# A change to a kernel

A Trainium2 kernel in raw Bass. Each change is traced through the code before it is run; then its result is given, and at the end why.

## The inputs

From the reference program:

~~~python
D_MODEL = 1024
BATCH = 1
SEQ = 256
DEPTH = 2
GRID_W = 64
CTX_LEN = 256
N_MIXERS = 4
HEAD_DIM = 64
ATTN_SCALE = HEAD_DIM ** -0.5
ROPE_THETA = 10000.0
NORM_EPS = 1e-6
Q_BLOCK = 128
N_MOD = 6
DA_HEADS = D_MODEL // (2 * HEAD_DIM)
NA_HEADS = D_MODEL // HEAD_DIM
NA_ROWS_MAX = 8
NA_COLS = 16
LRU_WIDTH = D_MODEL
LRU_BLOCK = 256
LRU_BLOCKS = LRU_WIDTH // LRU_BLOCK
LRU_CONV = 4
LRU_C = 8.0
GQA_Q_HEADS = D_MODEL // HEAD_DIM
GQA_KV_HEADS = GQA_Q_HEADS // 4
D_FF = 4 * D_MODEL
N_FOX = 6
N_DSA = 5
N_SB = 5
N_IDX_HEADS = 8
IDX_DIM = 64
TOPK_MAX = 256
N_MEM = 256
N_CA_HEADS = 4
CA_HEAD_DIM = 128
D_FF_2 = 2816
N_BRANCH = 3
HALF_STEP = 0.5
FGATE_BIAS_OFFSET = 3.0
FOX_W = N_FOX * HEAD_DIM
DSA_W = N_DSA * HEAD_DIM
SB_W = N_SB * HEAD_DIM
CA_W = N_CA_HEADS * CA_HEAD_DIM
IN_SPLITS = (3 * FOX_W, N_FOX, 3 * DSA_W, N_IDX_HEADS * IDX_DIM, IDX_DIM, N_IDX_HEADS, 3 * SB_W, N_BRANCH * D_MODEL)
_drawn_inputs = setup_inputs
def setup_inputs(seed=0):
    out = dict(first_inputs(seed))
    for name, value in second_inputs(seed + 1).items():
        if name != "x":
            out[name + "_2"] = value
    return out
def setup_inputs(seed=0):
    import zlib
    import numpy as np
    out = dict(_drawn_inputs(seed))
    spreads = {}
    factors = {'norm1_g': 6.374,
     'norm2_g': 3.005,
     'a_q_norm_g': 8.0,
     'a_k_norm_g': 8.0,
     'a_lambda_q1': 4.54,
     'a_lambda_k1': 5.833,
     'a_lambda_q2': 4.504,
     'a_lambda_k2': 5.464,
     'a_subln_g': 5.749,
     'b_q_norm_g': 8.0,
     'b_k_norm_g': 8.0,
     'b_rpb': 8.0,
     'ffn1_norm_2': 4.157,
     'mix_norm_2': 2.883,
     'b_fgate_2': 49.704,
     'ca_norm_2': 8.0,
     'mem_norm_2': 8.0,
     'ffn2_norm_2': 5.457,
     'final_norm_2': 7.895}
    for name, (base, spread) in spreads.items():
        noise = np.random.default_rng([zlib.crc32(name.encode()), seed]).standard_normal(out[name].shape)
        drawn = base * np.exp(spread * noise) if base else spread * noise
        out[name] = jnp.asarray(drawn.astype(out[name].dtype))
    for name, factor in factors.items():
        out[name] = (out[name] * factor).astype(out[name].dtype)
    return out
~~~

## The kernel

This version passes the check below. Parts that the changes do not touch are left out, as marked.

~~~python
import math
from contextlib import ExitStack
import numpy as np
import concourse.bass as bass
from concourse import mybir
F32 = mybir.dt.float32
F32R = mybir.dt.float32r
I32 = mybir.dt.int32
ALU = mybir.AluOpType
ACT = mybir.ActivationFunctionType
P = 128
D = 1024
KT = D // P
S = 256
CTX = slice(0, S)
LAT = slice(S, 2 * S)
ALL = slice(0, 2 * S)
DEPTH = 2
HEAD = 64
GRID_W = 64
FF1 = 4 * D
FF2 = 2816
# ... lines 23 to 55 left out
BANKS = 4
# ... lines 57 to 68 left out
def constant_pack():
# ... lines 70 to 111 left out
    half = HEAD // 2
# ... lines 113 to 116 left out
class Pool:
    def __init__(self, banks, full, free):
        self.banks, self.full, self.free = banks, full, free
        self.n, self.emptied, self.where = 0, 0, {}
    def take(self, key):
        assert key not in self.where, key
        t = self.where[key] = self.n
        self.n += 1
        return self.banks[t % BANKS]
    def taken(self):
        return max(0, self.n - BANKS + 1)
    def nth(self, key):
        return self.where[key] + 1
    def bank(self, key):
        t = self.where[key]
        assert t == self.emptied, (key, t, self.emptied)
        self.emptied += 1
        return self.banks[t % BANKS]
class Seen:
    def __init__(self):
        self.count = {}
    def more(self, sem, n=1):
        self.count[sem.name] = self.count.get(sem.name, 0) + n
        return self.count[sem.name]
# ... lines 141 to 147 left out
def head_norm(i, lag):
    h, rest = divmod(i - lag, 4)
    return h if rest == 0 and 0 <= h < DA_HEADS else None
def stick_step(i, lag):
    h, rest = divmod(i - lag, 2)
# ... lines 153 to 172 left out
def program(nc, I, out):
    ctx = ExitStack()
    with ctx:
        start = (nc.sbuf_base + 31) // 32 * 32
        here, where = [start], {}
        ctx.enter_context(nc.sbuf_tensor("arena", [P, ARENA // 4], F32))
        def over(name, shape, at, dt=F32):
            where[name] = at
            return nc.alloc_sbuf_tensor_at(name, shape, dt, offset=at)
        def place(name, shape, dt=F32):
            t = over(name, shape, here[0], dt)
            here[0] += (4 * int(np.prod(shape[1:])) + 31) // 32 * 32
            assert here[0] <= start + ARENA, name
            return t
        sems = {}
        def sem(name):
# ... lines 189 to 203 stand in the diff
        con = place("con", [P, PACK.shape[1]])
        cols = place("cols", [P, N_ROWS])
        MOD = place("MOD", [P, DEPTH, N_MOD * KT, 2])
        AM = place("AM", [P, 2, KT, 2])
        gq = place("gq", [P, 6])
        lamt = place("lamt", [P, 8])
        bfg = place("bfg", [P, DEPTH, N_FOX])
        RS = place("RS", [P, 2 * S])
        RM = place("RM", [P, S])
        XQ = place("XQ", [P, 2, 2 * S])
        T12 = place("T12", [P, 2, S])
        T1, T2 = T12[:, 0, :], T12[:, 1, :]
        NT = T12[:, :, :].rearrange("p a b -> p (a b)")
        Lb = place("Lb", [P, 4, 512])
        Pb = place("Pb", [P, 6, 512])
        PT = place("PT", [P, 2, 512])
        TMP = place("TMP", [P, 2, 512])
        SQ = place("SQ", [P, 2, 512])
        RQ = place("RQ", [P, 2, 512])
        mx = place("mx", [P, 2, 4])
        nm = place("nm", [P, 2, 2])
        rs = place("rs", [P, 3, 2])
        rr = place("rr", [P, 3, 2])
        score = XQ
# ... lines 228 to 282 left out
        X_AT, MEM_AT = 8, 0
# ... lines 284 to 288 left out
        v_full, v_free = sem("v_full"), sem("v_free")
        A, V = Pool(pa, a_full, a_free), Pool(pv, v_full, v_free)
# ... lines 291 to 294 left out
        t_ready = sem("t_ready")
        hi_ready = sem("hi_ready")
        lo_ready = sem("lo_ready")
# ... lines 298 to 316 left out
        o_sq = sem("o_sq")
        lam_p = sem("lam_p")
        lam_e = sem("lam_e")
        pos_in = sem("pos_in")
        fb_ready = sem("fb_ready")
        ang_ok = sem("ang_ok")
# ... lines 323 to 328 stand in the diff
        z_dif = sem("z_dif")
        silu_ready = sem("silu_ready")
        log_ready = sem("log_ready")
        m_hi = sem("m_hi")
        m_ready = sem("m_ready")
# ... lines 334 to 342 left out
        def block_of(tiles, width, *parts, split=True):
            blocks.append((split, tiles, width, parts))
# ... lines 345 to 375 left out
        def ffn_weights(gu, down):
# ... lines 377 to 379 left out
            half = FF2 // 2
# ... lines 381 to 383 left out
        def head_out(w, heads, last=slice(0, HEAD)):
# ... lines 385 to 464 left out
        for name, key in (("norm1", "norm1_g"), ("norm2", "norm2_g"), ("bmod", "b_mod"), ("ffn1", "ffn1_norm_2"),
                          ("mix", "mix_norm_2"), ("ca", "ca_norm_2"), ("mem", "mem_norm_2"), ("ffn2", "ffn2_norm_2"),
                          ("subln", "a_subln_g")):
            put_rows(name, I[key].rearrange("l (k p) -> (l k) p", p=P))
        put_rows("final", I["final_norm_2"].rearrange("(k p) -> k p", p=P))
        for name, key in (("aq", "a_q_norm_g"), ("ak", "a_k_norm_g"), ("bq", "b_q_norm_g"), ("bk", "b_k_norm_g")):
# ... lines 471 to 479 left out
        def _(pe):
# ... lines 481 to 501 left out
                state["split"] += 1
                pe.wait_ge(w_split, 2 * (p + 1))
                return view(Wh[:, p % SPLIT, :], i), view(Wl[:, p % SPLIT, :], i)
            def used(pool, key, block=None):
                done[state["block"] if block is None else block] = (pool.full, pool.nth(key))
# ... lines 507 to 512 stand in the diff
                    pe.wait_ge(pool.free, pool.taken())
                bank = pool.take(key)
                for i, (a, b) in enumerate(pairs):
                    if ready:
                        pe.wait_ge(lo_ready, seen.more(lo_ready))
                    m = passes(o(bank), a, b, i == 0, i == len(pairs) - 1)
                m.then_inc(pool.full, 1)
            def group(pool, key, o, pairs):
                if pool.taken():
                    pe.wait_ge(pool.free, pool.taken())
                bank = pool.take(key)
                for i, (a, b, ready) in enumerate(pairs):
                    if ready is not None:
                        ready()
                    last = i == len(pairs) - 1
                    mm(o(bank), a, b, i == 0, last, pool.full if last else None)
            def ht(cols_):
                return lambda k: (HTh[:, k, cols_], HTl[:, k, cols_])
            def hx(k):
                return quarter(HTh, X_AT + k), quarter(HTl, X_AT + k)
            def quarters(at, rows=lambda k: slice(0, P)):
                return lambda k: (quarter(HTh, at(k))[rows(k), :], quarter(HTl, at(k))[rows(k), :])
            def linear(pool, key, n0, offsets, x, N, ready=False, rows=lambda k: slice(0, P), tile_ready=lo_ready):
                wh, wl = split_slot()
                tiles = wh.shape[1]
                def weight(k, c):
                    return wh[rows(k), k, c:c + P], wl[rows(k), k, c:c + P]
# ... lines 540 to 546 left out
            def side_by_side(keys, N, tiles, weight, x, tile_ready=lo_ready):
                banks = []
                for pool, key in keys:
                    if pool.taken():
                        pe.wait_ge(pool.free, pool.taken())
                    banks.append(pool.take(key))
                for k in range(tiles):
                    pe.wait_ge(tile_ready, seen.more(tile_ready))
                    for j, (pool, key) in enumerate(keys):
                        m = passes(banks[j][:, 0:N], weight(k, j), x(k), k == 0, k == tiles - 1)
                        if k == tiles - 1:
                            m.then_inc(pool.full, 1)
# ... lines 559 to 570 left out
            def norm(key, tcols):
                N = tcols.stop - tcols.start
                group(A, key, lambda b: b[:, 0:N],
                      [(C("ones")[:, 0:P], squares(k)[:, 0:N], lambda: pe.wait_ge(sq_ready, seen.more(sq_ready)))
                       for k in range(KT)])
            def turn_in(key, tok, tiles):
                for k in range(KT):
                    if V.taken():
                        pe.wait_ge(v_free, V.taken())
# ... lines 580 to 582 left out
            def turn_rows(key, rows):
                if V.taken():
                    pe.wait_ge(v_free, V.taken())
                n = rows.shape[0]
                m = nc.tensor.transpose(V.take(key)[:, 0:n], rows, C("ident")[0:n, 0:n])
                m.then_inc(v_full, 1)
            def condition_rows(pool, key):
                w = raw_slot()
                if pool.taken():
                    pe.wait_ge(pool.free, pool.taken())
# ... lines 593 to 599 left out
            def modulation(i):
# ... lines 601 to 612 left out
                if V.taken():
                    pe.wait_ge(v_free, V.taken())
# ... lines 615 to 619 left out
            def next_modulation(n):
                if n < LATER_MOD:
                    condition_rows(A, ("modr", n))
                if n:
                    pe.wait_ge(a_free, A.nth(("modr", n - 1)))
                    if A.taken():
                        pe.wait_ge(a_free, A.taken())
# ... lines 627 to 630 left out
            def attention(tag, kind, todo, scores, values, dv, o_rows, also=lambda i: None):
                for i in range(len(todo) + 3):
                    if i < len(todo):
                        for m in range(2 if kind == "diff" else 1):
                            pairs = scores(*todo[i], m)
                            if V.taken():
                                pe.wait_ge(v_free, V.taken())
                            b = V.take((tag, "S", i, m))
                            for j, (q, k, *where) in enumerate(pairs):
                                last = j == len(pairs) - 1
                                mm(b[:, where[0] if where else slice(0, todo[i][2])], q, k, j == 0, last,
                                   v_full if last else None)
                    if 0 <= i - 2 < len(todo):
# ... lines 644 to 646 left out
                        if A.taken():
                            pe.wait_ge(a_free, A.taken())
# ... lines 649 to 664 left out
            def near_attention(tag):
                for s in range(len(NEAR_STEPS) + 3):
                    if s < len(NEAR_STEPS):
                        pair, t = NEAR_STEPS[s]
                        for m in range(2):
                            if V.taken():
                                pe.wait_ge(v_free, V.taken())
                            mm(V.take((tag, "S", s, m))[:, 0:512], Qn[sub(m), pair, t * P:(t + 1) * P],
                               Ka[sub(m), pair, 0:512], True, True, v_full)
                    if 0 <= s - 2 < len(NEAR_STEPS):
                        for m in range(2):
                            pe.wait_ge(pn_ready, seen.more(pn_ready))
                            if A.taken():
                                pe.wait_ge(a_free, A.taken())
# ... lines 679 to 682 left out
                    if s >= 3:
                        pair, t = NEAR_STEPS[s - 3]
                        pe.wait_ge(a_free, A.nth((tag, "T", s - 3, 1)))
                        if V.taken():
                            pe.wait_ge(v_free, V.taken())
# ... lines 688 to 694 left out
            def first_layer(i):
# ... lines 696 to 701 left out
                for j in range(order + 2):
                    if j < order:
                        if j % 2 == 0:
                            wh, wl = split_slot()
# ... lines 706 to 708 left out
                        def weight(k, f):
                            return wh[:, k, f * P:(f + 1) * P], wl[:, k, f * P:(f + 1) * P]
# ... lines 711 to 752 left out
                else:
# ... lines 754 to 757 left out
                    N, tc = S, LAT
# ... lines 759 to 761 left out
                norm(("n2", i), tc)
                for c in range(FF1 // P // CHUNK + 1):
# ... lines 764 to 766 left out
                    if i == DEPTH - 1 and c == MEMORY_CHUNK + 1:
                        norm(("nm",), CTX)
# ... lines 769 to 771 left out
                    if c:
                        pe.wait_ge(lo_ready, seen.more(lo_ready, CHUNK))
                        hid = (c - 1) % 2
                        for half in range(2):
                            linear(V, ("dn", i, c - 1), 4 * half, (0, P, 2 * P, 3 * P),
                                   lambda k: (HID1h[:, hid, k, 0:N], HID1l[:, hid, k, 0:N]), N)
            def ffn(l, which):
                tag = ("f", l, which)
                for j in range(FF2 // P):
                    wh, wl = split_slot()
# ... lines 782 to 792 stand in the diff
                half = FF2 // P // 2
                for n in range(KT):
                    if V.taken():
                        pe.wait_ge(v_free, V.taken())
                    b = V.take(((tag, "dn"), n))
                    for r in range(2):
                        wh, wl = split_slot()
                        for k in range(half):
# ... lines 801 to 808 stand in the diff
                            done[state["block"]] = (w_used, state["used"])
                        else:
                            m.then_inc(v_full, 1)
                            used(V, ((tag, "dn"), n))
            def section_pairs(tag):
                for j, offsets in enumerate(((0, P), (0, HEAD), (0, P))):
                    linear(A, (tag, "qk"), 2 * j, offsets, hx, S)
# ... lines 816 to 821 left out
            def mixer(l):
                norm(("mix", l), LAT)
                for n in range(3):
                    linear(A, ("fqk", l), 2 * n, (0, P), hx, S, n == 0)
# ... lines 826 to 829 left out
                for n in range(2):
                    linear(A, (("iq", l), "qk"), 2 * n, (0, P), hx, S)
                wh, wl = split_slot()
                group3(A, (("ik", l), 0), lambda b: b[:, 0:S], [((wh[:, k, 0:P], wl[:, k, 0:P]), hx(k)) for k in range(KT)])
# ... lines 834 to 840 left out
                for j, offsets in enumerate(((0, P), (0, HEAD), (0, P))):
                    linear(A, (("sb", l), "qk"), 2 * j, offsets, hx, S)
                    if j == 0:
                        pe.wait_ge(f_ready, seen.more(f_ready))
                        if V.taken():
                            pe.wait_ge(v_free, V.taken())
# ... lines 847 to 860 left out
                def gate(j):
                    if j % 2 == 0:
                        gate_weights[:] = split_slot()
                    wh, wl = gate_weights
# ... lines 865 to 887 left out
                def stick(step_):
                    h = stick_step(step_, 0)
                    if h is not None:
                        if V.taken():
                            pe.wait_ge(v_free, V.taken())
# ... lines 893 to 897 left out
                    if h is not None:
                        pe.wait_ge(z_one, seen.more(z_one))
                        l1 = Z[:, h % 3, :]
                        if V.taken():
                            pe.wait_ge(v_free, V.taken())
# ... lines 903 to 962 left out
            for t in range(2):
                for half in range(2):
                    if A.taken():
                        pe.wait_ge(a_free, A.taken())
# ... lines 967 to 971 left out
        def _(act):
            seen = Seen()
            steps = [0]
            def step(ins):
                steps[0] += 1
                ins.then_inc(act_step, 1)
                act.wait_ge(act_step, steps[0])
            qn_base = [0]
            prepared = [0]
            def prepare():
                p = prepared[0]
                if p == len(splits):
                    return
                prepared[0] += 1
                i = splits[p]
                act.wait_ge(w_ready[i % RING], loaded(i))
                if p >= SPLIT:
                    full, value = done[splits[p - SPLIT]]
                    act.wait_ge(full, value)
                for runs in halves_of(i):
                    for rows, a, b in runs:
                        ins = nc.scalar.activation(Wh[rows, p % SPLIT, a:b], ring[rows, i % RING, a:b], ACT.Copy)
                    ins.then_inc(w_hi, 1)
            def rounded(hi, t):
                act.wait_ge(t_ready, seen.more(t_ready))
                nc.scalar.activation(hi, t, ACT.Copy).then_inc(hi_ready, 1)
            def square(k, tcols, source):
                act.wait_ge(v_free, V.nth(source))
                nc.scalar.activation(squares(k)[:, 0:tcols.stop - tcols.start], XT[:, k, tcols], ACT.Square).then_inc(sq_ready, 1)
# ... lines 1001 to 1016 left out
            def shifted(shift, tcols, layer):
                for k in range(KT):
                    act.wait_ge(t_ready, seen.more(t_ready))
# ... lines 1020 to 1023 left out
            def norm(key, tcols, root, shift=None, mean=XQ[:, 0, :], split=False, layer=0):
                N = tcols.stop - tcols.start
                act.wait_ge(a_full, A.nth(key))
                b = A.bank(key)
                inverse_root(root[:, 0:N], mean[:, 0:N], b[:, 0:N], D)
                if shift is not None:
                    shifted(shift, tcols, layer)
                elif split:
                    for k in range(KT):
                        rounded(quarter(HTh, X_AT + k), TMP[:, k % 2, 0:S])
# ... lines 1034 to 1078 left out
            def first_layer(i):
# ... lines 1080 to 1119 left out
                if i == 0:
                    todo = units("diff")
                    def head_norms(step_):
                        h = head_norm(step_, 7)
                        if h is not None:
                            act.wait_ge(v_free, V.nth((("att", i), "O", 4 * h + 3)))
                            nc.scalar.activation(SQ[:, h % 2, :], Oa[:, h, :], ACT.Square).then_inc(o_sq, 1)
# ... lines 1127 to 1153 left out
                for c in range(FF1 // P // CHUNK + 1):
                    if i == DEPTH - 1 and c == MEMORY_CHUNK + 1:
                        for k in range(KT):
                            square(k, CTX, ("m", k))
                        norm(("nm",), CTX, RM, None, SQ[:, 0, :])
                    if c < FF1 // P // CHUNK:
                        if c >= 2:
                            act.wait_ge(v_full, V.nth((("dn", i, c - 2), KT - 1)))
                        for j in range(CHUNK):
                            copy((("up", i), c * CHUNK + j), XQ[:, j % 2, 0:N], lambda b: b[:, 0:N], 1.0, ACT.Relu)
                            if j % 2:
                                prepare()
                            rounded(HID1h[:, c % 2, j, 0:N], TMP[:, j % 2, 0:N])
                    if c == FF1 // P // CHUNK and i == DEPTH - 1:
                        scaled_block(("dn", i, c - 1))
                    elif c:
                        for half in range(2):
                            if c == FF1 // P // CHUNK:
                                square_block(("dn", i, c - 1), half, 4, ALL)
                            else:
                                prepare()
            def scaled(k):
                rounded(quarter(HTh, X_AT + k), TMP[:, k % 2, 0:S])
            def scaled_block(key):
                log_exp_table()
                for k in range(KT):
                    scaled(k)
                    square(k, LAT, (key, k))
                    if k % 4 == 3:
# ... lines 1183 to 1198 stand in the diff
                        square_block((tag, "dn"), n, 1, LAT)
                    return
                for n in range(KT):
                    prepare()
                    if n:
                        scaled(n - 1)
                        square(n - 1, LAT, ((tag, "dn"), n - 1))
# ... lines 1206 to 1209 left out
                square(KT - 1, LAT, ((tag, "dn"), KT - 1))
            def index(l, n):
                for t, h in index_steps(n):
# ... lines 1213 to 1215 left out
                    b = A.bank(("ix", l, t, h))
                    if i >= 2:
                        act.wait_ge(ix_used, l * 2 * N_IDX + i - 1)
                    nc.scalar.activation(TMP[:, i % 2, 0:nk], b[:, 0:nk], ACT.Relu).then_inc(a_free, 1)
            def pairs_of(key, dst, scale=lambda j: 1.0, func=ACT.Copy):
                for j, x in enumerate(dst):
# ... lines 1222 to 1224 left out
            def section_values(key, dst, cut_, after=lambda n: None):
# ... lines 1226 to 1230 left out
                for t in range(2):
# ... lines 1232 to 1236 left out
                    nc.scalar.activation(dst[:, t, 256:], b[:, cut_:cut_ + n], ACT.Copy).then_inc(a_free, 1)
# ... lines 1238 to 1241 left out
            def mixer(l):
# ... lines 1243 to 1262 left out
                def stick(step_):
# ... lines 1264 to 1271 left out
                    if h is not None:
                        act.wait_ge(v_free, V.nth(("za", l, h)))
                        nc.scalar.activation(TMP[:, h % 2, :], ZL[:, h % 4, :], ACT.Exp).then_inc(z_exp, 1)
# ... lines 1275 to 1299 left out
                for n in range(KT):
                    act.wait_ge(t_ready, seen.more(t_ready))
                    nc.scalar.activation(quarter(HTh, M_AT[n]), TMP[:, n % 2, 0:S], ACT.Copy).then_inc(m_hi, 1)
# ... lines 1303 to 1330 left out
            act.wait_ge(v_full, V.nth("cond"))
            b = V.bank("cond")
            act.wait_ge(c_zero, 1)
            nc.scalar.activation(cT[:, :, 0], b[:, 0:KT], ACT.Silu).then_inc(c_ready, 1)
            act.wait_ge(c_ready, 1)
            nc.scalar.activation(cT[:, :, 1], b[:, KT:2 * KT], ACT.Silu).then_inc(v_free, 1)
# ... lines 1337 to 1351 left out
        def _(dve):
# ... lines 1353 to 1355 left out
            def step(ins):
                steps[0] += 1
                ins.then_inc(dve_step, 1)
                dve.wait_ge(dve_step, steps[0])
            def halves(tcols):
                return [(LAT, 0)] if tcols == LAT else [(CTX, 1), (LAT, 0)]
            def copy_in(key, dst, src, lo=None):
                dve.wait_ge(v_full, V.nth(key))
                b = V.bank(key)
                ins = v.tensor_copy(dst, src(b))
                if lo is not None:
                    step(ins)
                    ins = v.tensor_tensor(lo, src(b), dst.bitcast(F32), ALU.subtract)
                ins.then_inc(v_free, 1)
            prepared = [0]
            def prepare():
                p = prepared[0]
                if p == len(splits):
                    return
                prepared[0] += 1
                i = splits[p]
                for half, runs in enumerate(halves_of(i)):
                    dve.wait_ge(w_hi, 2 * p + half + 1)
                    for rows, a, b in runs:
                        ins = v.tensor_tensor(Wl[rows, p % SPLIT, a:b], ring[rows, i % RING, a:b],
                                              Wh[rows, p % SPLIT, a:b].bitcast(F32), ALU.subtract)
                    ins.then_inc(w_split, 1)
            def rest(hi, lo, t):
                dve.wait_ge(hi_ready, seen.more(hi_ready))
                v.tensor_tensor(lo, t, hi.bitcast(F32), ALU.subtract).then_inc(lo_ready, 1)
                dve.wait_ge(lo_ready, seen.more(lo_ready))
# ... lines 1387 to 1404 left out
            def modulation():
# ... lines 1406 to 1414 left out
                dve.wait_ge(v_full, V.nth(("mod", 0)))
# ... lines 1416 to 1418 left out
                v.tensor_tensor(MOD[:, 0, 0:n, 1], b[:, 1:2 * n:2], col("bmod", 0, n), ALU.add).then_inc(v_free, 1)
# ... lines 1420 to 1433 left out
            def normed(terms, shift):
                for k in range(KT + 1):
                    if k < KT:
                        for half, gain, r in terms:
                            ins = v.scalar_tensor_tensor(TMP[:, k % 2, half], XT[:, k, half], gain(k), r, ALU.mult, ALU.mult)
                        ins.then_inc(t_ready, 1)
                    if k:
                        j = k - 1
                        dve.wait_ge(hi_ready, seen.more(hi_ready))
                        for half, _, _ in terms:
                            t, hi = TMP[:, j % 2, half], HTh[:, j, half].bitcast(F32)
                            ins = v.scalar_tensor_tensor(HTl[:, j, half], t, shift(j, half), hi, ALU.add, ALU.subtract)
                        ins.then_inc(lo_ready, 1)
                        dve.wait_ge(lo_ready, seen.more(lo_ready))
# ... lines 1448 to 1453 left out
            def normed_quarters(tcols, gain, r, at, tiles=range(KT)):
                for k in range(tiles.start, tiles.stop + 1):
                    if k < tiles.stop:
                        v.scalar_tensor_tensor(TMP[:, k % 2, 0:S], XT[:, k, tcols], gain(k), r, ALU.mult, ALU.mult).then_inc(t_ready, 1)
                    if k > tiles.start:
                        rest(quarter(HTh, at + k - 1), quarter(HTl, at + k - 1), TMP[:, (k - 1) % 2, 0:S])
            def norm(key, name, k0):
                root(key, RS, S)
                normed_quarters(LAT, lambda k: col(name, k0 + k), RS[:, 0:S], X_AT)
            def residual_gated(keys, i, gate, tcols, per_block, tiles=range(KT)):
                for k in tiles:
                    dve.wait_ge(v_full, V.nth(keys(k)))
                    b = V.bank(keys(k))
                    for half, w in halves(tcols):
                        at = half.start - tcols.start
                        m = v.scalar_tensor_tensor(XT[:, k, half], b[:, at:at + S], MOD[:, i, gate * KT + k, w:w + 1],
                                                   XT[:, k, half], ALU.mult, ALU.add)
# ... lines 1471 to 1473 left out
            def residual(keys, factor, tiles=range(KT), per_block=0):
                for k in tiles:
                    dve.wait_ge(v_full, V.nth(keys(k)))
                    b = V.bank(keys(k))
                    v.scalar_tensor_tensor(XT[:, k, LAT], b[:, 0:S], factor, XT[:, k, LAT],
# ... lines 1479 to 1484 stand in the diff
            def attention(tag, kind, todo, mask, scale, o_dst, also=lambda i: None):
                maps = 2 if kind == "diff" else 1
                for i in range(len(todo) + 3):
                    if i < len(todo):
                        n = todo[i][2]
                        for m in range(maps):
                            key = (tag, "S", i, m)
                            dve.wait_ge(v_full, V.nth(key))
                            b = V.bank(key)
                            v.tensor_tensor_reduce(Lb[:, i % 2 * 2 + m, 0:n], b[:, 0:n], mask(*todo[i]), -scale, -NEG,
                                                   ALU.add, ALU.min, nm[:, i % 2, m:m + 1]).then_inc(v_free, 1)
                    if 0 <= i - 1 < len(todo):
# ... lines 1497 to 1499 left out
                        step(v.reciprocal(rr[:, u % 3, 0:maps], rs[:, u % 3, 0:maps]))
                        p0 = Pb[:, u % 3 * 2, 0:n]
                        if maps == 1:
                            v.tensor_scalar(p0, p0, rr[:, u % 3, 0:1], None, ALU.mult).then_inc(pn_ready, 1)
                        else:
                            step(v.tensor_tensor(rr[:, u % 3, 1:2], rr[:, u % 3, 1:2], lamt[:, 5:6], ALU.mult))
                            step(v.tensor_scalar(p0, p0, rr[:, u % 3, 0:1], None, ALU.mult))
                            v.scalar_tensor_tensor(p0, Pb[:, u % 3 * 2 + 1, 0:n], rr[:, u % 3, 1:2], p0,
                                                   ALU.mult, ALU.add).then_inc(pn_ready, 1)
# ... lines 1509 to 1515 left out
            def near_attention(tag):
                for s in range(len(NEAR_STEPS) + 3):
                    if s < len(NEAR_STEPS):
# ... lines 1519 to 1521 left out
                        for m in range(2):
                            h = 2 * pair + m
                            key = (tag, "S", s, m)
                            at, first = s % 2 * 2 + m, mx[:, s % 2, m:m + 1]
                            dve.wait_ge(v_full, V.nth(key))
# ... lines 1527 to 1529 left out
                            v.tensor_tensor_reduce(Lb[:, at, LAT], b[:, LAT], bias[h // 4][:, t, h % 4, :], -1.0, first,
                                                   ALU.add, ALU.min, nm[:, s % 2, m:m + 1]).then_inc(v_free, 1)
# ... lines 1532 to 1544 left out
            def rotated(x, m, key, cos, sin):
                step(v.tensor_tensor(T1[0:m, :], x, cos[0:m, :], ALU.mult))
                dve.wait_ge(v_full, V.nth(key))
                b = V.bank(key)
                v.tensor_tensor(T2[0:m, :], b[0:m, 0:S], sin[0:m, :], ALU.mult).then_inc(v_free, 1)
                dve.wait_ge(v_free, V.nth(key))
                v.tensor_tensor(x, T1[0:m, :], T2[0:m, :], ALU.add).then_inc(q_ready, 1)
                dve.wait_ge(q_ready, seen.more(q_ready))
            def first_layer(i):
# ... lines 1554 to 1560 left out
                for j in range(len(tiles) + 1):
                    if j < len(tiles):
# ... lines 1563 to 1570 left out
                        v.scalar_tensor_tensor(x[:, 0:n], x[:, 0:n], g, r, ALU.mult, ALU.mult).then_inc(qn_ready, 1)
# ... lines 1572 to 1576 left out
                if i == 0:
                    todo = units("diff")
                    def head_norms(step_):
                        h = head_norm(step_, 10)
                        if h is not None:
# ... lines 1582 to 1584 left out
                            v.scalar_tensor_tensor(TMP[:, h % 2, :], Oa[:, h, :], gq[:, 4:5], r, ALU.mult, ALU.mult)\
                             .then_inc(t_ready, 1)
# ... lines 1587 to 1604 left out
                for c in range(FF1 // P // CHUNK + 1):
# ... lines 1606 to 1609 left out
                    if c < FF1 // P // CHUNK:
                        for j in range(CHUNK):
                            key = (("up", i), c * CHUNK + j)
                            t = TMP[:, j % 2, 0:N]
                            dve.wait_ge(a_free, A.nth(key))
                            v.tensor_tensor(t, XQ[:, j % 2, 0:N], XQ[:, j % 2, 0:N], ALU.mult).then_inc(t_ready, 1)
                            if j % 2:
                                prepare()
                            rest(HID1h[:, c % 2, j, 0:N], HID1l[:, c % 2, j, 0:N], t)
                    if c == FF1 // P // CHUNK and i == DEPTH - 1:
                        for k in range(KT):
                            residual_gated(lambda k: (("dn", i, c - 1), k), i, 5, tc, KT + 1, [k])
                            follow((("dn", i, c - 1), k), "ffn1", 0, k)
                    elif c:
                        residual_gated(lambda k: (("dn", i, c - 1), k), i, 5, tc, 4)
            def scaled(name, l, k):
                v.tensor_scalar(TMP[:, k % 2, 0:S], XT[:, k, LAT], col(name, l * KT + k), None, ALU.mult).then_inc(t_ready, 1)
            def scaled_rest(k):
                rest(quarter(HTh, X_AT + k), quarter(HTl, X_AT + k), TMP[:, k % 2, 0:S])
            def follow(key, name, l, k):
                dve.wait_ge(v_free, V.nth(key))
                scaled(name, l, k)
                if k:
                    scaled_rest(k - 1)
                if k == KT - 1:
                    scaled_rest(k)
                if k % 4 == 3:
# ... lines 1637 to 1665 stand in the diff
                        if k == KT - 1:
                            scaled_rest(k)
                    prepare()
            def search(t, part, parts):
                n = P * (t + 1)
                w = work[:, 0:n]
                causal = C("ncausal")[:, t * S:t * S + n]
                if part == 0:
                    step(v.tensor_tensor(w, score[:, t, 0:n], causal, ALU.add))
                for _ in range(TOPK // 8 // parts):
                    step(v.max(top8[:, :], w))
                    step(v.match_replace(w, top8[:, :], w, TAKEN))
                if part == parts - 1:
                    step(v.tensor_scalar(w, w, 0.5 * (NEG + TAKEN), NEG, ALU.is_gt, ALU.mult))
                    step(v.tensor_tensor(nkeep[:, t, 0:n], w, causal, ALU.min))
            def merge(l, br, blocks_=range(2)):
                dve.wait_ge(g_ready, 3 * l + br + 1)
                for n in [4 * c + j for c in blocks_ for j in range(4)]:
                    key = (("br", l, br), n)
                    dve.wait_ge(v_full, V.nth(key))
                    b = V.bank(key)
# ... lines 1687 to 1689 left out
                    v.tensor_tensor(dst, b[:, 0:S], G[:, br * KT + n, :], ALU.mult).then_inc(v_free, 1)
# ... lines 1691 to 1693 left out
                    if br == 2:
                        dve.wait_ge(v_free, V.nth(key))
                        v.tensor_tensor(TMP[:, n % 2, 0:S], M[:, n, :], dst, ALU.add).then_inc(t_ready, 1)
                    if n % 4 == 3:
                        prepare()
            def mixer(l):
# ... lines 1700 to 1705 left out
                for t in range(2):
                    dve.wait_ge(a_free, A.nth((("fv", l, 1), t)))
                    ins = v.tensor_tensor(fga[:, t, :], fga[:, t, :], bfg[:, l, :], ALU.add)
# ... lines 1709 to 1715 left out
                for t in range(2):
                    dve.wait_ge(v_full, V.nth((("iw", l), t)))
                    b = V.bank((("iw", l), t))
                    v.tensor_scalar(wix[:, t, :], b[:, 0:N_IDX], float(np.float32(N_IDX ** -0.5)),
                                    float(np.float32(HEAD ** -0.5)), ALU.mult, ALU.mult).then_inc(v_free, 1)
                dve.wait_ge(v_free, V.nth((("iw", l), 1)))
                prepare()
                def index(n):
                    for t, h in index_steps(n):
# ... lines 1725 to 1730 left out
                        else:
                            ins = v.scalar_tensor_tensor(s, x, wix[:, t, h:h + 1], s, ALU.mult, ALU.add)
# ... lines 1733 to 1753 left out
                def stick(step_):
# ... lines 1755 to 1764 left out
                    if h is not None:
                        dve.wait_ge(v_full, V.nth(("za", l, h)))
                        b = V.bank(("za", l, h))
                        v.tensor_tensor(ZL[:, h % 4, :], b[:, 0:512], ZL[:, h % 4, :], ALU.add).then_inc(v_free, 1)
# ... lines 1769 to 1810 left out
            def angles():
# ... lines 1812 to 1818 left out
                step(v.tensor_scalar(T1, T1, -magic, None, ALU.add))
# ... lines 1820 to 1822 left out
                for c in (turn1, turn2, turn3):
                    step(v.scalar_tensor_tensor(T2, T1, -c, T2, ALU.mult, ALU.add))
                lim = 3.1415925
                cos, sin = C("cos"), C("sin")
                step(v.tensor_scalar(cos, T2, pi / 2, None, ALU.add))
                step(v.tensor_scalar(T1, cos, pi, -2 * pi, ALU.is_gt, ALU.mult))
                step(v.tensor_tensor(cos, cos, T1, ALU.add))
                step(v.tensor_scalar(cos, cos, lim, -lim, ALU.min, ALU.max))
# ... lines 1831 to 1836 left out
                mixer(l)
                cross(l)
                ffn(l, 2)
            root(("fin",), RS, S)
            for k in range(KT):
                v.scalar_tensor_tensor(HTf[:, k, LAT], XT[:, k, LAT], col("final", k), RS[:, 0:S],
# ... lines 1843 to 1848 stand in the diff
            nc.gpsimd.memset(cT, 0.0).then_inc(c_zero, 1)
            for tile, p0, n, lo, hi, src in row_loads:
                pool.dma_start(rowt[p0:p0 + n, tile, lo:hi], src).then_inc(rows_in, 16)
            for j, name in enumerate(("a_lambda_q1", "a_lambda_k1", "a_lambda_q2", "a_lambda_k2")):
                pool.dma_start(lamv[:, j, :], spread(I[name], [[1, HEAD]])).then_inc(small_in, 16)
            pool.dma_start(bfg[:, :, :], spread(I["b_fgate_2"], [[N_FOX, DEPTH], [1, N_FOX]])).then_inc(small_in, 16)
            pool.wait_ge(const_in, 16)
            pool.wait_ge(v_free, V.nth((("dn", 0, FF1 // P // CHUNK - 1), KT - 1)))
# ... lines 1857 to 1862 left out
            for s in range(len(NEAR_STEPS)):
                pool.wait_ge(rr_ready, s + 1)
                for m in range(2):
                    p = Pb[:, s % 3 * 2 + m, :]
                    nc.gpsimd.tensor_scalar(p, p, rr[:, s % 3, m:m + 1], None, ALU.mult).then_inc(pn_ready, 1)
                if s in (0, 4):
                    pool.wait_ge(bias_late[s // 4], 16 * 16)
                if s < 8:
                    for n in range(s % 4 * 2, s % 4 * 2 + 2):
                        mask_columns(2 + s // 4, n)
            pool.wait_ge(v_free, V.nth((("att", 1), "O", len(NEAR_STEPS) - 1)))
# ... lines 1874 to 1879 stand in the diff
                        z = Z[:, h % 3, :]
                        pool.wait_ge(z_dif, l * N_SB + h + 1)
                        nc.gpsimd.tensor_tensor(z, z, C("before"), ALU.mult).then_inc(z_one, 1)
                    h = stick_step(step_, 6)
                    if h is not None:
                        w = TMP[:, h % 2, :]
                        pool.wait_ge(z_exp, l * N_SB + h + 1)
                        nc.gpsimd.tensor_tensor(w, w, C("before"), ALU.mult).then_inc(z_att, 1)
                for n in range(KT):
# ... lines 1889 to 1894 stand in the diff
            sp.dma_start(rowc[0:KT, 0, :], I["c"].rearrange("l (k p) -> (l k) p", p=P)).then_inc(cond_in, 16)
            sp.dma_start(rowc[KT:2 * KT, 0, :], I["c_ctx"].rearrange("(k p) -> k p", p=P)).then_inc(cond_in, 16)
            for i, (_, tiles, width, parts) in enumerate(blocks):
                if i >= RING:
                    if blocks[i - RING][0]:
                        sp.wait_ge(w_split, 2 * (splits.index(i - RING) + 1))
# ... lines 1901 to 1930 left out
~~~

## The check

Each version is built for the chip and then run in the instruction-level simulator with its race detector on. The run must end, and the outputs must be finite and agree with the reference within bounds. A version can fail by a data race, a semaphore race, a deadlock, NaN or inf, wrong values, a read of memory that it has not written, or a refusal by the build. The simulator fills memory that was never written with NaN and refuses most reads of bytes that still belong to an earlier tile.

## Change 1, to the kernel above

~~~diff
--- before.py
+++ after.py
@@ -189,15 +189,15 @@
             sems[name] = ctx.enter_context(nc.semaphore(name))
             return sems[name]
         XT = place("XT", [P, KT, 2 * S])
-        HTh = place("HTh", [P, KT, 2 * S], F32R)
-        HTl = place("HTl", [P, KT, 2 * S], F32R)
-        HTf = over("HTf", [P, KT, 2 * S], where["HTh"])
-        Oa = over("Oa", [P, KT, 2 * S], where["HTl"])
+        HT = place("HT", [P, 2, KT, 2 * S], F32R)
+        HTh, HTl = HT[:, 0], HT[:, 1]
+        HTf = over("HTf", [P, KT, 2 * S], where["HT"])
+        Oa = over("Oa", [P, KT, 2 * S], where["HT"] + 4 * KT * 2 * S)
         BIG = place("BIG", [P, 14336])
         HID1h = over("HID1h", [P, 2, CHUNK, 2 * S], where["BIG"], F32R)
         HID1l = over("HID1l", [P, 2, CHUNK, 2 * S], where["BIG"] + 4 * 2 * CHUNK * 2 * S, F32R)
-        HID2h = over("HID2h", [P, FF2 // P, S], where["BIG"], F32R)
-        HID2l = over("HID2l", [P, FF2 // P, S], where["BIG"] + 4 * FF2 // P * S, F32R)
+        HID2 = over("HID2", [P, 2, FF2 // P, S], where["BIG"], F32R)
+        HID2h, HID2l = HID2[:, 0], HID2[:, 1]
         ring = place("ring", [P, RING, SLOT])
         Wh = place("Wh", [P, SPLIT, SLOT], F32R)
         Wl = place("Wl", [P, SPLIT, SLOT], F32R)
@@ -323,6 +323,9 @@
         rope_ok = sem("rope_ok")
         fe_ready = sem("fe_ready")
         f_ready = sem("f_ready")
+        low_ready = sem("low_ready")
+        g_scaled = sem("g_scaled")
+        u_scaled = sem("u_scaled")
         ix_used = sem("ix_used")
         ch_ready = sem("ch_ready")
         g_ready = sem("g_ready")
@@ -507,6 +510,13 @@
             def passes(o, a, b, first, last):
                 for j, (x, y) in enumerate(((a[0], b[1]), (a[1], b[0]), (a[0], b[0]))):
                     m = nc.tensor.matmul(o, lhsT=x, rhs=y, start=first and j == 0, stop=last and j == 2)
+                return m
+            def wide_passes(b, w, x, first, last):
+                if not first:
+                    nc.tensor.matmul(b[:, 0:S], lhsT=w[1], rhs=x[:, 0, :], start=False, stop=False)
+                m = nc.tensor.matmul(b.rearrange("p (a n) -> p a n", a=2), lhsT=w[0], rhs=x, start=first, stop=last)
+                if first:
+                    nc.tensor.matmul(b[:, 0:S], lhsT=w[1], rhs=x[:, 0, :], start=False, stop=False)
                 return m
             def group3(pool, key, o, pairs, ready=False):
                 if pool.taken():
@@ -782,11 +792,19 @@
                     keys = [(V, (tag, "g", j)), (V, (tag, "u", j))]
                     def weight(k, s):
                         return wh[:, k, s * P:(s + 1) * P], wl[:, k, s * P:(s + 1) * P]
-                    if j == 0:
-                        side_by_side(keys, S, KT, weight, hx)
-                    else:
-                        for s, (pool, key) in enumerate(keys):
-                            group3(pool, key, lambda b: b[:, 0:S], [(weight(k, s), hx(k)) for k in range(KT)])
+                    banks = []
+                    for pool, key in keys:
+                        if pool.taken():
+                            pe.wait_ge(pool.free, pool.taken())
+                        banks.append(pool.take(key))
+                    for k, s in [(k, s) for k in range(KT) for s in range(2)] if j == 0 else \
+                            [(k, s) for s in range(2) for k in range(KT)]:
+                        if j == 0 and s == 0:
+                            pe.wait_ge(lo_ready, seen.more(lo_ready))
+                        x = HT[:, :, (X_AT + k) // 2, (X_AT + k) % 2 * S:(X_AT + k) % 2 * S + S]
+                        m = wide_passes(banks[s], weight(k, s), x, k == 0, k == KT - 1)
+                        if k == KT - 1:
+                            m.then_inc(v_full, 1)
                     used(V, (tag, "u", j))
                     if j == 0:
                         norm((tag, "n"), LAT)
@@ -801,8 +819,7 @@
                             kk = r * half + k
                             if n == 0:
                                 pe.wait_ge(lo_ready, seen.more(lo_ready))
-                            m = passes(b[:, 0:S], (wh[:, k, :], wl[:, k, :]), (HID2h[:, kk, :], HID2l[:, kk, :]),
-                                       kk == 0, kk == 2 * half - 1)
+                            m = wide_passes(b, (wh[:, k, :], wl[:, k, :]), HID2[:, :, kk, :], kk == 0, kk == 2 * half - 1)
                         if r == 0:
                             m.then_inc(w_used, 1)
                             state["used"] += 1
@@ -1183,16 +1200,23 @@
                         prepare()
             def ffn(l, which):
                 tag = ("f", l, which)
-                for j in range(FF2 // P):
-                    if j == 0:
+                tiles = FF2 // P
+                def upper_half(key, t):
+                    act.wait_ge(v_full, V.nth(key))
+                    nc.scalar.activation(t[:, S:2 * S], V.banks[(V.nth(key) - 1) % BANKS][:, S:2 * S], ACT.Copy).then_inc(low_ready, 1)
+                for j in range(tiles + 1):
+                    if j < tiles:
+                        upper_half((tag, "g", j), XQ[:, j % 2, :])
+                    if j:
+                        rounded(HID2h[:, j - 1, :], TMP[:, (j - 1) % 2, 0:S])
+                    if j < tiles:
                         prepare()
-                        norm((tag, "n"), LAT, RS)
-                    act.wait_ge(v_free, V.nth((tag, "g", j)))
-                    g = XQ[:, j % 2, 0:S]
-                    nc.scalar.activation(g, g, ACT.Silu).then_inc(silu_ready, 1)
-                    if j:
-                        prepare()
-                    rounded(HID2h[:, j, :], TMP[:, j % 2, 0:S])
+                        upper_half((tag, "u", j), TMP[:, j % 2, :])
+                        if j == 0:
+                            norm((tag, "n"), LAT, RS)
+                        act.wait_ge(g_scaled, seen.more(g_scaled))
+                        g = XQ[:, j % 2, 0:S]
+                        nc.scalar.activation(g, g, ACT.Silu).then_inc(silu_ready, 1)
                 if which == 1 or l == DEPTH - 1:
                     for n in range(KT):
                         prepare()
@@ -1479,6 +1503,12 @@
                                            ALU.mult, ALU.add).then_inc(v_free, 1)
                     if per_block and (k + 1) % per_block == 0:
                         prepare()
+            def wide_residual(key, factor, k):
+                dve.wait_ge(v_full, V.nth(key))
+                b = V.bank(key)
+                step(v.scalar_tensor_tensor(XT[:, k, LAT], b[:, 0:S], factor, XT[:, k, LAT], ALU.mult, ALU.add))
+                v.scalar_tensor_tensor(XT[:, k, LAT], b[:, S:2 * S], factor, XT[:, k, LAT],
+                                       ALU.mult, ALU.add).then_inc(v_free, 1)
             def zeros(n):
                 z = C("zero")
                 return bass.AP(tensor=z.tensor, offset=z.offset, ap=[list(z.ap[0]), [0, n]])
@@ -1637,29 +1667,30 @@
                     prepare()
             def ffn(l, which):
                 tag = ("f", l, which)
-                for j in range(FF2 // P):
+                tiles = FF2 // P
+                def halves_added(key, t):
+                    dve.wait_ge(v_full, V.nth(key))
+                    b = V.bank(key)
+                    dve.wait_ge(low_ready, seen.more(low_ready))
+                    v.tensor_tensor(t[:, 0:S], b[:, 0:S], t[:, S:2 * S], ALU.add).then_inc(v_free, 1)
+                for j in range(tiles + 1):
                     if j == 0:
                         prepare()
                         root((tag, "n"), RS, S)
-                    dve.wait_ge(v_full, V.nth((tag, "g", j)))
-                    b = V.bank((tag, "g", j))
-                    v.tensor_tensor(XQ[:, j % 2, 0:S], b[:, 0:S], RS[:, 0:S], ALU.mult).then_inc(v_free, 1)
-                    dve.wait_ge(v_full, V.nth((tag, "u", j)))
-                    b = V.bank((tag, "u", j))
-                    t = TMP[:, j % 2, 0:S]
-                    v.tensor_tensor(t, b[:, 0:S], RS[:, 0:S], ALU.mult).then_inc(v_free, 1)
-                    dve.wait_ge(v_free, V.nth((tag, "u", j)))
-                    dve.wait_ge(silu_ready, seen.more(silu_ready))
-                    v.tensor_tensor(t, t, XQ[:, j % 2, 0:S], ALU.mult).then_inc(t_ready, 1)
+                    if j < tiles:
+                        halves_added((tag, "g", j), XQ[:, j % 2, :])
                     if j:
+                        rest(HID2h[:, j - 1, :], HID2l[:, j - 1, :], TMP[:, (j - 1) % 2, 0:S])
+                    if 0 < j < tiles:
                         prepare()
-                    rest(HID2h[:, j, :], HID2l[:, j, :], t)
+                    if j < tiles:
+                        halves_added((tag, "u", j), TMP[:, j % 2, :])
                 early = which == 2 and l < DEPTH - 1
                 for k in range(KT):
                     prepare()
                     if early and k:
                         scaled_rest(k - 1)
-                    residual(lambda k: ((tag, "dn"), k), 0.5, [k])
+                    wide_residual(((tag, "dn"), k), 0.5, k)
                     if early:
                         dve.wait_ge(v_free, V.nth(((tag, "dn"), k)))
                         scaled("ffn1", l + 1, k)
@@ -1843,6 +1874,17 @@
                                        ALU.mult, ALU.mult).then_inc(h_ready, 1)
         @block.gpsimd
         def _(pool):
+            gated = Seen()
+            def products(tag):
+                for j in range(FF2 // P):
+                    g, t, r = XQ[:, j % 2, 0:S], TMP[:, j % 2, 0:S], RS[:, 0:S]
+                    pool.wait_ge(v_free, V.nth((tag, "g", j)))
+                    nc.gpsimd.tensor_tensor(g, g, r, ALU.mult).then_inc(g_scaled, 1)
+                    pool.wait_ge(v_free, V.nth((tag, "u", j)))
+                    nc.gpsimd.tensor_tensor(t, t, r, ALU.mult).then_inc(u_scaled, 1)
+                    pool.wait_ge(u_scaled, gated.more(u_scaled))
+                    pool.wait_ge(silu_ready, gated.more(silu_ready))
+                    nc.gpsimd.tensor_tensor(t, t, g, ALU.mult).then_inc(t_ready, 1)
             def mask_columns(c, n):
                 x = bias[c][:, n // 4, n % 4, :]
                 nc.gpsimd.tensor_tensor(x, x, C("ncol"), ALU.add).then_inc(bias_ok, 1)
@@ -1874,6 +1916,7 @@
             pool.dma_start(posi[:, :], spread(I["positions_2"], [[1, S]])).then_inc(pos_in, 16)
             pool.dma_start(memtok[:, :, :], I["mem_2"][0].rearrange("(t p) d -> p t d", p=P)).then_inc(mem_in, 16)
             for l in range(DEPTH):
+                products(("f", l, 1))
                 for step_ in range(STICK_STEPS):
                     h = stick_step(step_, 3)
                     if h is not None:
@@ -1889,6 +1932,7 @@
                     pool.wait_ge(m_hi, l * KT + n + 1)
                     nc.gpsimd.tensor_tensor(quarter(HTl, M_AT[n]), TMP[:, n % 2, 0:S],
                                             quarter(HTh, M_AT[n]).bitcast(F32), ALU.subtract).then_inc(m_ready, 1)
+                products(("f", l, 2))
         @block.sync
         def _(sp):
             sp.dma_start(con[:, 0:P], I["pack"][:, 0:P]).then_inc(ident_in, 16)
~~~

### Trace

1. Hunks in order.
- Allocation: `HT` [P,2,8,512] replaces `HTh`/`HTl`, which become views. `HTf` and `Oa` alias its halves. `HID2` [P,2,22,256] replaces `HID2h`/`HID2l`.
- Semaphores: `low_ready`, `g_scaled`, `u_scaled`.
- PE: `wide_passes`, two matmuls per tile, one of 512 columns.
- PE ffn up: banks taken by hand from V, operands `HT[:, :, tile, quarter]`; down: `HID2[:, :, kk, :]`.
- ACT ffn: `upper_half` copies columns 256:512 of the bank into the upper half of XQ/TMP; `rounded` runs one tile late.
- DVE: `wide_residual`, `halves_added`; `rest` runs one tile late.
- Pool: `products` scales by RS and multiplies, and now increments `t_ready`.

2. Addresses. `HT` takes 4·2·8·512 = 32768 bytes per partition, and each former tensor took 16384. `where["HT"] + 4 * KT * 2 * S` is +16384, which is `HT[:, 1]`. For HID2 the old low offset was 4·2816//128·256 = 22528, and 22·256·4 = 22528. All bytes stay in place, and HID2 ends at 45056 of BIG's 57344. Whether an omitted line still names `where["HTl"]` is not visible; the printed uses are converted.

3. Does `wide_passes` compute the same three products? For k = 0 the wide matmul with `start=first` writes wh·xh into columns 0:256 and wh·xl into 256:512, then wl·xh is added to 0:256. For k > 0 the narrow one adds first and the wide one follows with `stop=last`. The Trainium skill's PSUM page says that a `first_mm` matmul clears the bits of the whole bank and that later ones add where the bit is set. The start covers all 512 columns and nothing else starts in that bank, so the group is sound. The output is 512 fp32, exactly one bank. The two halves sum to the old three terms.

4. Is the increment on the last matmul? At k = 7 (`first` false) `m` is the wide matmul, issued last. In the down loop `m` at r = 0, k = 10 and at r = 1, kk = 21 is wide also. Matmuls complete in program order, so `v_full` and `w_used` cover the narrow ones.

5. Operand index. X_AT + k runs from 8 to 15: tile 4 column 0 through tile 7 column 256. The body of `quarter` is left out; the index agrees with sixteen quarters of 256 over eight tiles, but that cannot be proved here. Likewise `b.rearrange("p (a n) -> p a n", a=2)` needs `b` to be 512 wide. `mm(V.take(...)[:, 0:512]` supports the width; whether the bank object offers `rearrange` is left out.

6. Bank identity on ACT: `V.banks[(V.nth(key) - 1) % BANKS]`. `nth` is t+1, so this is t % 4, as in `take`. It does not advance `emptied`, and DVE calls `V.bank` in the order g0, u0, g1, u1, matching the takes. The assertion holds.

7. Can ACT and DVE collide in one PSUM bank, or PE overwrite a bank ACT still reads? DVE runs `dve.wait_ge(low_ready, seen.more(low_ready))` before its read, and only its add increments `v_free`. ACT's read finishes before `low_ready`, so PE's reuse through `v_free` comes after both. `low_ready` has one producer, in the order g, u.

8. Deadlock, j = 0. PE does g0 and u0 interleaved (8 `lo_ready` waits), then norm. ACT: upper g0, prepare, upper u0, norm, wait `g_scaled`. DVE: prepare, root, add g0, add u0. DVE's root waits on ACT's norm, which needs only PE. Then add g0 frees g0, Pool scales it, ACT does Silu. No cycle.
Is slot 0 split before ACT blocks on `v_full` g0, now ahead of its prepare? In the old loop, ACT at j = 1 waited for g1 after only one prepare in the ffn, so at least one slot was ready on entry. The new code needs L + j ≥ j + 1, which L ≥ 1 satisfies. Prepares number 22 on both engines.

9. Middle trip, j = 5. ACT: upper g5, `rounded` 4, prepare, upper u5, wait g_scaled 5. `rounded` 4 needs Pool's product 4: u4 freed by DVE, silu 4 issued at the end of ACT's trip 4. DVE: add g5, `rest` 4 (hi_ready from ACT), prepare (w_hi from ACT), add u5. ACT's prepare at worst waits for `v_full` of u5, whose bank needs u3 freed, done in DVE's trip 3. Last trip j = 22: only `rounded` 21 and `rest` 21. Closed.

10. Reuse of XQ. ACT writes XQ[:,1,256:512] for g5 after g3 used it: ACT waited for g_scaled 3, and Pool waited for `v_free` of g3, so DVE's read is over. DVE writes XQ[:,1,0:256] for g5 after `rest` 3 in trip 4, which follows product 3 through t_ready and hi_ready. The default `mean=XQ[:, 0, :]` writes only columns 0:256 at j = 0, and DVE's add g0 follows `root`. Does that destroy upper g0? `mean[:, 0:N]` has N = 256, and the upper half begins at 256. Closed.

11. Reuse of TMP. ACT writes the upper half for u5 after `rounded` 3 in trip 4, which follows Pool and hence DVE's add of u3. DVE overwrites the lower half for u5 after `rest` 3, whose hi_ready wait covers ACT's read. Entry at j = 0: the `scaled_rest` work preceded the lo_ready that gated g0.

12. RS. Pool reads it after `v_free` of g0, issued by DVE after `root`. The omitted body of `root` is followed elsewhere by direct reads of RS in `normed_quarters`. The next writer is an ACT norm after `rounded` 21, thus after Pool's last read.

13. Does `t_ready` with two producers make a semaphore race? Before: the last DVE increments feed ACT, then lo_ready; PE waits for all eight before g0 fills, and Pool's first increment needs g0 freed. After: DVE's next `scaled` follows `rest` 21, which needs hi_ready, hence Pool's 22nd increment. The producers never overlap. ACT still counts 22.

14. Pool hazards. `t·r` then `t·g` is guarded by `u_scaled` and `silu_ready`; g after Silu is guarded by the latter. All operands are SBUF, so the ban on GpSimd touching PSUM is respected. `gated` counts `silu_ready` from zero; the only printed increments are in ffn. Pool meets `products(("f", l, 1))` before the stick loop and the second call after the m loop. The engines' first ffn call is left out, while `mixer(l)`, `cross(l)`, `ffn(l, 2)` fits that order.

15. `wide_residual`: two dependent DVE updates with `step` between them, `v_free` on the second. ACT's `square` waits for that `v_free`. Each instruction has one PSUM input. `HID2[:, :, kk, :]` is gated by DVE's lo_ready, which follows ACT's hi_ready.

16. Weighing. No fault is found in arithmetic, order or reuse. The riskiest new access is ACT's read of a V bank beside DVE and PE, closed by the `low_ready` wait ahead of the add that increments `v_free`. The residue is in omitted definitions: the bank's `rearrange`, `quarter`, other `silu_ready` uses. The forecast is a pass, with a build refusal the likeliest alternative.

Verdict before the run: it passes the check (chance of passing: 82 in 100).

### Result

The version passed the check. It also gave the right result on a Trainium2 chip.

## Why change 1 passed

A near version read memory that it had not written, or went out of bounds:

~~~text
RuntimeError: Attempt to read data for sbuf tensor HT_52 (id: 10) accessed memory that's potentially conflicting with
  - HTh_50 (line 181, 
~~~

From that version to this one:

~~~diff
--- before.py
+++ after.py
@@ -190,16 +190,13 @@
             return sems[name]
         XT = place("XT", [P, KT, 2 * S])
-        HTh = place("HTh", [P, KT, 2 * S], F32R)
-        HTl = place("HTl", [P, KT, 2 * S], F32R)
-        HT = over("HT", [P, 2, KT, 2 * S], where["HTh"], F32R)
-        assert where["HTl"] == where["HTh"] + 4 * KT * 2 * S
-        HTf = over("HTf", [P, KT, 2 * S], where["HTh"])
-        Oa = over("Oa", [P, KT, 2 * S], where["HTl"])
+        HT = place("HT", [P, 2, KT, 2 * S], F32R)
+        HTh, HTl = HT[:, 0], HT[:, 1]
+        HTf = over("HTf", [P, KT, 2 * S], where["HT"])
+        Oa = over("Oa", [P, KT, 2 * S], where["HT"] + 4 * KT * 2 * S)
         BIG = place("BIG", [P, 14336])
         HID1h = over("HID1h", [P, 2, CHUNK, 2 * S], where["BIG"], F32R)
         HID1l = over("HID1l", [P, 2, CHUNK, 2 * S], where["BIG"] + 4 * 2 * CHUNK * 2 * S, F32R)
-        HID2h = over("HID2h", [P, FF2 // P, S], where["BIG"], F32R)
-        HID2l = over("HID2l", [P, FF2 // P, S], where["BIG"] + 4 * FF2 // P * S, F32R)
         HID2 = over("HID2", [P, 2, FF2 // P, S], where["BIG"], F32R)
+        HID2h, HID2l = HID2[:, 0], HID2[:, 1]
         ring = place("ring", [P, RING, SLOT])
         Wh = place("Wh", [P, SPLIT, SLOT], F32R)
@@ -516,6 +513,10 @@
                 return m
             def wide_passes(b, w, x, first, last):
-                nc.tensor.matmul(b.rearrange("p (a n) -> p a n", a=2), lhsT=w[0], rhs=x, start=first, stop=last)
-                return nc.tensor.matmul(b[:, 0:S], lhsT=w[1], rhs=x[:, 0, :], start=False, stop=last)
+                if not first:
+                    nc.tensor.matmul(b[:, 0:S], lhsT=w[1], rhs=x[:, 0, :], start=False, stop=False)
+                m = nc.tensor.matmul(b.rearrange("p (a n) -> p a n", a=2), lhsT=w[0], rhs=x, start=first, stop=last)
+                if first:
+                    nc.tensor.matmul(b[:, 0:S], lhsT=w[1], rhs=x[:, 0, :], start=False, stop=False)
+                return m
             def group3(pool, key, o, pairs, ready=False):
                 if pool.taken():
~~~

The easiest place to break is the new wide operand, `x = HT[:, :, (X_AT + k) // 2, ...]`. It reads the high and low halves together, while ACT and DVE write those bytes through `HTh` and `HTl`.

In this version `HT = place(...)` is the tensor and `HTh, HTl = HT[:, 0], HT[:, 1]` are views of it, so writes and reads share one name. `HID2h, HID2l = HID2[:, 0], HID2[:, 1]` does the same for the down projection.

The near version placed `HTh` and `HTl` as separate tensors and laid `HT` over them with `over("HT", ..., where["HTh"], F32R)`. The addresses were identical, yet the simulator refused: a read of `HT_52` "accessed memory that's potentially conflicting with" `HTh_50`. The rule comes from the check's text and the message: most reads of bytes written under one tensor are refused when made under another that overlaps it.

The near version also differs in `wide_passes`, where the narrow matmul always came last. Its products are the same three, and the message does not concern it; no run of that order alone is shown.

`Oa`, `HTf` and the `HID1`/`HID2` pairs still overlap other names. Likely they pass because each is rewritten under its own name before it is read. The given chip run was right too; a chip run of the near version is not given.

The trace in hindsight. The forecast was right, but the deciding risk was not argued. Step 2 checked only addresses ("All bytes stay in place"), which the near version satisfies as well: its assert demands the same 16384-byte offset. The trace noted in step 1 that `HTh` and `HTl` "become views" without asking under which name the bytes are written and read. Step 15 treated `HID2` only by order.

Steps 3, 7 and 10 to 13 do close the accumulation, bank sharing and reuse risks. Steps 5, 12 and 14 rested partly on left-out code: `quarter`, the bank's `rearrange`, `root`, the first ffn call. The pass settles that these build and run as used.

To carry over. When a change reads two buffers through one combined operand, check that the writers use views of that same tensor; the simulator refuses most reads of bytes written under one name and read under an overlapping second name, even where the addresses are equal.
